# A change to a kernel

A Trainium2 kernel in raw Bass. Each change is traced through the code before it is run; then its result is given, and at the end why.

## The inputs

From the reference program:

~~~python
D_MODEL = 1024
BATCH = 1
SEQ = 2048
DEPTH = 2
DEC_BATCH = 8
DEC_SEQ = 16
PAST_LEN = 128
CHUNK = 64
N_PAST_CHUNKS = 8
PAST_BAND = N_PAST_CHUNKS * CHUNK
BAND = (N_PAST_CHUNKS + 1) * CHUNK
MIX_WIDTH = 3 * D_MODEL // 4
X_WIDTH = D_MODEL // 4
D_INNER = MIX_WIDTH + X_WIDTH
HD_A = 64
H_A = MIX_WIDTH // HD_A
REL_CLIP = 128
DK_B = 128
DV_B = 128
H_B = MIX_WIDTH // DK_B
H_X = 4
HD_X = X_WIDTH // H_X
N_MEM = 256
N_MIXERS = 2
N_A = (DEPTH + 1) // 2
N_B = DEPTH // 2
D_PROJ = 3 * MIX_WIDTH + X_WIDTH + D_INNER
EPS = 1e-6
NEG = -1e30
F32 = jnp.float32
kernel_name = 'hybrid_streaming_encoder_step'
_drawn_inputs = setup_inputs
def setup_inputs(seed: int = 0) -> dict:
    key = jax.random.key(seed)
    ks = jax.random.split(key, 18)
    band_len = min(PAST_BAND, PAST_LEN)
    def nrm(k, shape, s=1.0):
        return s * jax.random.normal(k, shape, F32)
    return {
        'x_prompt': nrm(ks[0], (BATCH, SEQ, D_MODEL)),
        'x_sample': nrm(ks[1], (DEC_BATCH, DEC_SEQ, D_MODEL)),
        'cache_a_k': nrm(ks[2], (N_A, DEC_BATCH, band_len, H_A, HD_A)),
        'cache_a_v': nrm(ks[3], (N_A, DEC_BATCH, band_len, H_A, HD_A)),
        'state_b': nrm(ks[4], (N_B, DEC_BATCH, H_B, DK_B, DV_B), 0.3),
        'cache_mem_k': nrm(ks[5], (DEPTH, DEC_BATCH, N_MEM, H_X, HD_X)),
        'cache_mem_v': nrm(ks[6], (DEPTH, DEC_BATCH, N_MEM, H_X, HD_X)),
        'mem_prompt': nrm(ks[7], (BATCH, N_MEM, D_MODEL)),
        'ln_g': 1.0 + nrm(ks[8], (DEPTH, D_MODEL), 0.02),
        'w_in': nrm(ks[9], (DEPTH, D_MODEL, D_PROJ), D_MODEL ** -0.5),
        'w_out': nrm(ks[10], (DEPTH, D_INNER, D_MODEL), D_INNER ** -0.5),
        'rel_bias_table': nrm(ks[11], (N_A, H_A, 2 * REL_CLIP + 1), 0.5),
        'lower_bounds': nrm(ks[12], (N_B, MIX_WIDTH)),
        'hgrn_norm_g': 1.0 + nrm(ks[13], (N_B, MIX_WIDTH), 0.02),
        'mem_norm_g': 1.0 + nrm(ks[14], (DEPTH, D_MODEL), 0.02),
        'w_mem_kv': nrm(ks[15], (DEPTH, D_MODEL, 2 * X_WIDTH), D_MODEL ** -0.5),
        'final_g': 1.0 + nrm(ks[16], (D_MODEL,), 0.02),
    }
def setup_inputs(seed=0):
    import zlib
    import numpy as np
    out = dict(_drawn_inputs(seed))
    spreads = {}
    factors = {'hgrn_norm_g': 6.024, 'mem_norm_g': 2.773, 'final_g': 2.858}
    for name, (base, spread) in spreads.items():
        noise = np.random.default_rng([zlib.crc32(name.encode()), seed]).standard_normal(out[name].shape)
        drawn = base * np.exp(spread * noise) if base else spread * noise
        out[name] = __import__('jax').numpy.asarray(drawn.astype(out[name].dtype))
    for name, factor in factors.items():
        out[name] = (out[name] * factor).astype(out[name].dtype)
    return out
~~~

## The kernel

This version passes the check below. Parts that the changes do not touch are left out, as marked.

~~~python
from contextlib import ExitStack
import concourse.bass as bass
from concourse import mybir
F32 = mybir.dt.float32
F32R = mybir.dt.float32r
U32 = mybir.dt.uint32
ALU = mybir.AluOpType
ACT = mybir.ActivationFunctionType
AX_X = mybir.AxisListType.X
P = 128
D = 1024
KD = D // P
# ... lines 13 to 16 left out
SB, SL = 8, 16
MIX = 768
MG = MIX // P
# ... lines 20 to 23 left out
NG = (3 * MIX + XW + D) // P
# ... lines 25 to 32 left out
PASSES, TERMS, WPAIRS = NT // 4, 7, NG // 2
STEPS = TERMS * WPAIRS
ORDER = [0, 1, 2] + list(range(GG // 2, NG // 2)) + list(range(3, GG // 2))
def place(step):
    p, r = divmod(step, STEPS)
# ... lines 38 to 70 left out
class Semaphores:
    def __init__(self, nc, software):
        self.nc, self.held, self.ctx, self._software = nc, [], ExitStack(), software
    def __enter__(self):
        return self
    def __call__(self, name):
        self.held.append(self.ctx.enter_context(self.nc.semaphore(name)))
        return self.held[-1]
    def software(self, name):
        return self._software.enter_context(self.nc.semaphore(name))
# ... lines 81 to 91 left out
        last = [n for n in numbers if n + 1 not in numbers]
# ... lines 93 to 95 left out
        self.sem, self.loads = sem(name), []
# ... lines 97 to 101 left out
class Keep:
# ... lines 103 to 106 left out
    def borrow(self, sb_in):
        with ExitStack() as shadow:
            self.wkv = [sb_in(shadow)(f"bg_wkvb{i}", [P, 2, 2 * XW]) for i in (2, 3)]
# ... lines 110 to 112 left out
class Early:
    COUNT, TILES = 5, [TS, 0, 1, 2, 3]
    def __init__(self, nc, sem, sb_far, small, w_in, neg_half):
        x4 = sb_far("np_x4", [P, 4, D])
        self.x = [sb_far("np_xs", [P, D])[:]] + [x4[:, i] for i in range(4)]
# ... lines 118 to 120 left out
        self.junk = sb_far("np_junk", [P, D], mybir.dt.bfloat16)
# ... lines 122 to 130 left out
    def mean(self, nc, dve, t):
        dve.wait_ge(self.s_sq, t + 1)
        nc.vector.tensor_scalar(self.ms[:, t:t + 1], self.ss[:, t:t + 1], 1.0 / D, EPS, ALU.mult, ALU.add).then_inc(self.s_ms, 1)
# ... lines 134 to 144 left out
class Opening:
    RING = 5
    SWIDE = 2 * P + P
    def __init__(self, sem, sb, far):
        sb("pb_hold0", [P, (KD - 1) * D])
# ... lines 150 to 152 left out
        sb("pb_hold1", [P, (KD - 1) * D + MG * self.RING * P])
        self.vring = sb("pb_v", [P, self.RING, MIX])
# ... lines 155 to 159 left out
        self.HELD = self.RING * MIX + 2 * KD * P + MG * P + 2 * P + MG * P + KD * P
# ... lines 161 to 177 left out
    def load(self, sp, v, l, n):
# ... lines 179 to 182 left out
        def part(src, g, i):
            return src[:, SB * i:SB * (i + 1), g * P:(g + 1) * P]
        for at, to, src, done in ((0, self.raw[0], part(mk, 0, 0), self.s_raw[0]), (1, self.raw[1], part(mk, 0, 1), self.s_raw[0]),
# ... lines 186 to 188 left out
                                  (6, self.vspare[:, 2], part(mv, 1, 0), self.s_val[1]),
                                  (7, self.q[:], cols(GQ, MG), self.s_ldq), (8, self.xq[:], cols(GX, 2), self.s_ldq),
                                  (9, self.vT[:], cols(GV, MG), self.s_ldv),
                                  (10, self.gate[:, 0:2], cols(GG + MG, 2), self.s_ldg),
                                  (11, self.gate[:, 2:KD], cols(GG, MG), self.s_ldg),
                                  (12, self.k2, ak[:, :, 0:P], self.s_raw[2]), (13, self.v2, av[:, :, 0:P], self.s_val[2])):
# ... lines 195 to 201 stand in the diff
        self.qm = {m: sb(f"sm_q{m}", [P, MIX])[:] for m in (1, 2, 4, 8)}
# ... lines 203 to 210 stand in the diff
        self.qm[16], self.km[16] = (far(f"sm_{n}16", [P, MIX])[:] for n in "qk")
        self.qm[0], self.km[0], self.km[1], self.tm[1] = self.q, self.k, self.k, self.f
        self.s_ld, self.s_li, self.s_lx, self.s_lvals = (sem(f"sm_{n}") for n in ("ld", "li", "lx", "lvals"))
        self.s_lk = [sem(f"sm_lk{i}") for i in range(2)]
# ... lines 215 to 220 stand in the diff
        dve.wait_ge(self.s_ld, 48)
        nc.vector.tensor_tensor(self.qm[1], self.q, self.f, ALU.mult).then_inc(self.s_q1, 1)
    def step(self, nc, dve, i):
        m, two = 1 << (i - 1), self.two
        if i == 1:
            dve.wait_ge(self.s_q1, 1)
# ... lines 227 to 229 left out
        n = MIX // (2 * m)
# ... lines 231 to 245 left out
class Halves:
# ... lines 247 to 254 left out
    def slot(self, i, sb, shadowed):
        n, l = HALF + (SHALF if i < TERMS else 0), self.l
        self.hi[i] = sb(f"x{l}_hi{i}", [P, 4, n], F32R)
        with ExitStack() as shadow:
            self.sum[i] = shadowed(shadow)(f"x{l}_sum{i}", [P, 4, n])
        self.lo[i] = sb(f"x{l}_lo{i}", [P, 4, n], F32R)
    def raws(self, sb, shadowed):
        l = self.l
        with ExitStack() as shadow:
            self.raw0 = {(r, h): shadowed(shadow)(f"x{l}_raw0{r}{h}", [P, 4, HALF + SHALF]) for r in range(2) for h in range(2)}
# ... lines 265 to 295 left out
class Terms:
# ... lines 297 to 300 left out
    def __init__(self, sem, l, w_in, tsum):
# ... lines 302 to 307 left out
        self.s_dve, self.s_pool, self.s_hi, self.s_lo, self.s_mm, self.s_free = (
# ... lines 309 to 311 left out
    def raws(self, buf, ahead):
        self.raw.append(buf)
        self.first.append(ahead)
        ahead.loads = [(buf[:], self.pairs[ORDER[len(self.raw) - 1]])]
    def term(self, j, sb, shadowed):
        l = self.l
        self.hi[j] = sb(f"pj{l}_wh{j}", [P, 4, P], F32R)
        with ExitStack() as shadow:
            self.sum[j] = shadowed(shadow)(f"pj{l}_wt{j}", [P, 4, P])
# ... lines 321 to 337 left out
    def freed(self, eng, step):
        old = step - TERMS
        if 0 <= old < self.whole:
            eng.wait_ge(self.s_mm, old + 1)
# ... lines 342 to 350 left out
        on, done = (nc.vector, self.s_dve) if j in self.ON_DVE else (nc.gpsimd, self.s_pool)
# ... lines 352 to 368 left out
    def high(self, nc, act, step):
        p, c, j = place(step)
        wait(act, self.s_mm, step - TERMS + 1)
# ... lines 372 to 385 left out
class Room:
# ... lines 387 to 390 left out
    def more(self, l, sb):
        self.out.append(sb(f"pj{l}_out2", [P, 2, self.WIDE]))
# ... lines 393 to 397 left out
        self.eng, self.sem, self.n = eng, sem, 0
# ... lines 399 to 402 left out
def hybrid_encoder(nc, x_prompt, x_sample, cache_a_k, cache_a_v, state_b, cache_mem_k, cache_mem_v, mem_prompt,
                   ln_g, w_in, w_out, rel_bias_table, lower_bounds, hgrn_norm_g, mem_norm_g, w_mem_kv, final_g,
                   y_prompt, y_sample, a_k_prompt, a_v_prompt, b_state_prompt, mem_k_prompt, mem_v_prompt,
                   a_k_sample, a_v_sample, b_state_sample):
    top = ExitStack()
    with top, nc.allow_non_contiguous_dma(reason="channel vectors onto partitions, and the small bias table"):
        def dram(name, shape):
            return nc.dram_tensor(name, shape, F32, kind="Internal").ap()
        def sb_in(ctx):
            return lambda name, shape, dt=F32: ctx.enter_context(nc.sbuf_tensor(name, shape, dt))
        def sb_far_in(ctx):
            return lambda name, shape, dt=F32: ctx.enter_context(nc.sbuf_tensor(name, shape, dt, side="right"))
        def ps_in(ctx):
            return lambda name, shape, dt=F32: ctx.enter_context(nc.psum_tensor(name, shape, dt))
        software = top.enter_context(ExitStack())
        sb = sb_in(top)
        proj = dram("proj", (NG, P, NTOK))
        kgate = dram("kgate", (MG, P, NTOK))
        x_mid = dram("x_mid", (NT + 1, P, D))
# ... lines 422 to 431 left out
        seqmask = sb("seqmask", [P, SB])
# ... lines 433 to 440 left out
        band = ExitStack()
        sem_band = band.enter_context(Semaphores(nc, software))
        with ExitStack() as ctx:
            with Semaphores(nc, software) as sem:
                sb0 = sb_in(ctx)
                with ExitStack() as shadow:
                    opening = Opening(sem_band, sb_in(shadow), sb_far_in(shadow))
                with ExitStack() as shadow:
                    keep = Keep(sem, sb_in(shadow))
# ... lines 450 to 463 left out
        with Semaphores(nc, software) as sem3, ExitStack() as memory:
            with ExitStack() as outer:
                with Semaphores(nc, software) as sem1:
                    with ExitStack() as shadow:
                        early = Early(nc, sem1, sb_far_in(shadow), small, w_in, neg_half)
# ... lines 469 to 471 left out
                    with ExitStack() as shadow:
                        samp = Sample(sem2, sb_in(shadow), sb_far_in(shadow))
                    with ExitStack() as ctx:
# ... lines 475 to 480 left out
                        nat1 = far1("pj1_nat1", [P, D])
                        far1("pj1_wraw0_held", [P, KD, 2 * P])
                        far1("np_junk_held", [P, D], mybir.dt.bfloat16)
                        room.junk = early.junk
                        x.raws(sb1, sb_in)
                        room.nat = [sb1("pj1_nat0", [P, D]), nat1]
# ... lines 487 to 494 left out
                        for i in (1, 2, 0, 4, 5, 6):
                            x.slot(i, sb1, sb_in)
                        sb1("pj1_shift1", [P, 16])
                        for j in range(1, TERMS):
                            w.term(j, sb1, sb_in)
                        room.sums(1, sb1)
                        room.more(1, sb1)
                        project(nc, 1, sem1, ps_in, locals(), x, w, lambda t: x_mid[t], proj, None, room, early, samp, None)
                woh = sb_in(memory)("woh1", [P, KD, D], F32R)
                with ExitStack() as shadow:
                    wor = sb_in(shadow)("wor1", [P, KD, D])
                wol = sb_in(memory)("wol1", [P, KD, D], F32R)
                o_s = sb_far_in(memory)("o_s1", [P, D])
                ahead = Next(sem3, sb_in(memory))
                sample_mix(nc, sem2, sb_in, sb_far_in, ps_in, locals(), o_s, woh, wol, wor, samp, ahead)
            prompt_hgrn(nc, 1, sem3, sb_in, ps_in, locals(), o_s, woh, wol, wor, ahead)
def begin(nc, sem, sb_in, ps_in, v, x, w, x_of, keep):
    ident, g_ln, g_mem, g_hgrn, lb, lb1 = (v[n] for n in ("ident", "g_ln", "g_mem", "g_hgrn", "lb", "lb1"))
    neg_half, seqmask, mem_kT, mem_v, ext_row = (v[n] for n in ("neg_half", "seqmask", "mem_kT", "mem_v", "ext_row"))
    extv, kv, s_row, s_out = keep.extv, keep.kv, keep.s_row, keep.s_out
# ... lines 515 to 538 left out
    with ExitStack() as ctx:
        sb, ps = sb_in(ctx), ps_in(ctx)
        gall = sb("bg_gall", [44, P])
        tab = sb("bg_tab", [HA, 2 * CLIP + 1])
        xt = [sb(f"bg_x{i}", [P, D]) for i in range(RING)]
        sq = sb("bg_sq", [P, D], mybir.dt.bfloat16)
# ... lines 545 to 550 left out
        with nc.Block() as block:
# ... lines 552 to 644 left out
            def _(pool):
# ... lines 646 to 651 left out
                link(nc.gpsimd.affine_select(out=seqmask[:], in_=seqmask[:], compare_op=ALU.is_ge, fill=0.0,
                                             base=0, pattern=[[-SL, SB]], channel_multiplier=1))
                link(nc.gpsimd.affine_select(out=seqmask[:], in_=seqmask[:], compare_op=ALU.is_ge, fill=0.0,
                                             base=SL - 1, pattern=[[SL, SB]], channel_multiplier=-1))
# ... lines 656 to 659 left out
            def _(dve):
                link = Chain(dve, c_dve)
                def mean(s):
                    dve.wait_ge(s_sq, s + 1)
                    nc.vector.tensor_scalar(ms[:, s:s + 1], ss[:, s:s + 1], 1.0 / D, EPS, ALU.mult, ALU.add).then_inc(s_ms, 1)
# ... lines 665 to 778 left out
def project(nc, l, sem, ps_in, v, x, w, x_of, proj, keep, room, early, samp, opening):
    ident, g_ln, neg_half = v["ident"], v["g_ln"], v["neg_half"]
    ALL, TILES = PASSES * STEPS, 4 * (PASSES - 1)
    s_cp, s_cb, s_sig, s_post = (sem(f"pj{l}_{n}") for n in ("cp", "cb", "sig", "post"))
    s_mm = w.s_mm
    s_st = samp.s_store if l else opening.s_st
    s_st2 = samp.s_store2 if l else None
# ... lines 786 to 818 left out
    with ExitStack() as ctx:
        ps = ps_in(ctx)
        if room is None:
            room, sb = Room(), v["sb_in"](ctx)
            with ExitStack() as shadow:
                room.last = v["sb_in"](shadow)(f"pj{l}_sig_last", [P, 2, room.WIDE])
            room.nat = [sb(f"pj{l}_nat{i}", [P, D]) for i in range(2)]
            room.outs(l, sb)
            room.junk = sb(f"pj{l}_junk", [P, D], mybir.dt.bfloat16)
# ... lines 828 to 852 left out
        else:
            last = PASSES * WPAIRS - 1
            samp.stores = [stored(max(q for q in range(last + 1) if q % NOUT == i)) for i in range(NOUT)]
            samp.stores2 = [gates_stored(last + 1, b) for b in range(2)]
        with nc.Block() as block:
            @block.sync
            def _(sp):
# ... lines 860 to 876 left out
                def load_sample(c, j):
                    tok = slice(SEQ, NTOK)
                    if (c, j) == (1, 2):
# ... lines 880 to 885 left out
                        sp.wait_ge(s_mm, STEPS * (PASSES - 1))
                    for at, buf, src, s_in in (((1, 2), samp.q, proj[GQ:GQ + MG, :, tok], samp.s_ld),
                                               ((1, 5), samp.f, proj[GK:GK + MG, :, tok], samp.s_ld),
                                               ((2, 2), samp.k, v["kgate"][:, :, tok], samp.s_ld),
                                               ((2, 5), samp.iT, proj[GV:GV + MG, :, tok], samp.s_li),
                                               ((3, 2), samp.xq[:].rearrange("p g n -> p (g n)"), proj[GX:GX + 2, :, tok], samp.s_lx)):
                        if (c, j) == at:
                            sp.dma_start(buf.rearrange("p (h n) -> p h n", n=P), src.rearrange("g p n -> p g n")).then_inc(s_in, 16)
                    if 3 < c < 8 and j in (2, 5):
                        i = 2 * (c - 4) + j // 4
                        mk = v["cache_mem_k"][l].rearrange("b (t p) h d -> p (b t) (h d)", p=P)
                        sp.dma_start(samp.raw[:, 2 * i:2 * i + 2], mk[:, 2 * i:2 * i + 2]).then_inc(samp.s_lk[i // 4], 16)
                def load_band(c, j):
                    if (c, j) == (2, 2):
# ... lines 900 to 902 left out
                        sp.wait_ge(s_mm, STEPS * (PASSES - 1))
# ... lines 904 to 919 left out
                for t in range(ALL + 2 * TERMS):
                    step = t - 1 + TERMS
                    if t >= 1 and STEPS <= step < ALL and not kept(step):
                        w.fetch(sp, step)
                    step = t - 3 + TERMS
                    if t >= 3 and step < STEPS:
                        w.keep(sp, step)
                    if t >= 9 and (t - 9) % TERMS == 0 and pair(t - 9) < PASSES * WPAIRS and not each(pair(t - 9)):
                        store(pair(t - 9))
                    if t >= LATER and (t - LATER) % TERMS == 0 and pair(t - LATER) < PASSES * WPAIRS and each(pair(t - LATER)):
# ... lines 930 to 935 stand in the diff
            def _(pool):
                def load_raw(c):
                    pool.wait_ge(w.s_dve, len(w.ON_DVE) * (c - 1))
                    pool.wait_ge(w.s_pool, len(w.ON_POOL) * (c - 1))
                    if TERMS * (c - 2) < w.whole:
                        pool.wait_ge(w.s_mm, TERMS * (c - 2) + 5)
                    else:
# ... lines 943 to 955 left out
                for t in range(ALL):
                    step = t - 1 + TERMS
                    if t >= 1 and step < STEPS and step % TERMS in w.ON_POOL:
# ... lines 959 to 975 left out
            def _(act):
                def copy(step):
                    q, j = divmod(step, TERMS)
                    n = x.width(q // WPAIRS)
                    act.wait_ge(s_mm, step + 1)
# ... lines 981 to 1029 left out
                for t in range(ALL + 2 * TERMS):
                    if l == 0 and STEPS <= t < STEPS + TERMS * HA and t % TERMS == 2:
                        keep.widen(act, v["ext"], v["ext_row"], (t - STEPS) // TERMS)
                    if t >= 1 and t - 1 < ALL and (t - 1) % TERMS in (0, 1, 3):
# ... lines 1034 to 1037 left out
                    if t >= 2 and w.whole <= step < STEPS:
                        w.high(nc, act, step)
                    step = t - 3 + TERMS
                    if STEPS <= step < ALL and not kept(step):
# ... lines 1042 to 1047 left out
                    if p < PASSES - 1:
# ... lines 1049 to 1056 left out
                        for at, term in ((2, 2), (3, 3), (4, 4), (5, 5), (6, 6)):
                            if (c, j) == (WPAIRS - 1, at):
                                act.wait_ge(s_mm, STEPS * (p + 1) - TERMS + term - 1)
                                x.high(nc, act, p + 1, term)
                    if l and p == PASSES - 1 and j == 5 and 6 <= c < 6 + samp.STEPS:
                        samp.carry(nc, act, c - 5)
            @block.vector
            def _(dve):
                def combine(step):
                    q, j = divmod(step, TERMS)
                    n = x.width(q // WPAIRS)
                    dve.wait_ge(s_mm, step + 1)
# ... lines 1069 to 1106 left out
                def first_low(t):
                    if LOWS[t] in x.SUMS:
                        dve.wait_ge(s_mm, t)
# ... lines 1110 to 1132 left out
                for t in range(ALL + 2 * TERMS):
                    if t >= 1 and t - 1 < ALL and (t - 1) % TERMS in (2, 3, 4, 6):
# ... lines 1135 to 1138 left out
                    if t >= 1 and step < STEPS and step % TERMS in w.ON_DVE:
                        w.add(nc, dve, step)
                    step = t - 5 + TERMS
                    if t >= 5 and w.whole <= step < STEPS:
# ... lines 1143 to 1146 left out
                    if STEPS <= step < ALL and not kept(step):
# ... lines 1148 to 1153 left out
                    if p < PASSES - 1:
                        i = 4 * p + c // 2
                        if c in (1, 3, 5, 7) and j == 3:
                            dve.wait_ge(s_sq, i + 1)
                            nc.vector.tensor_scalar(ms[:, i:i + 1], ss[:, i:i + 1], 1.0 / D, EPS, ALU.mult, ALU.add).then_inc(s_ms, 1)
# ... lines 1159 to 1176 left out
                    if l and p == PASSES - 1 and (c, j) == (5, 5):
                        samp.product(nc, dve)
                    if l and p == PASSES - 1 and j == 5 and 6 <= c < 6 + samp.STEPS:
                        samp.step(nc, dve, c - 5)
            @block.tensor
            def _(pe):
# ... lines 1183 to 1209 left out
                for step in range(ALL):
# ... lines 1211 to 1228 left out
                    if step < w.whole:
# ... lines 1230 to 1232 left out
                        ins.then_inc(s_mm, 1)
# ... lines 1234 to 1241 left out
                    ins.then_inc(s_mm, 1)
# ... lines 1243 to 1247 left out
class Next:
    MASKED, BLK = 6, P // 4
    ROWS, LATE_ROWS = (0, 1, 2, 3, 6, 7, 4, 5), (6, 7)
    def __init__(self, sem, sb):
        self.s_out, self.s_wl = sem("sm_out"), sem("hg_wl")
        self.q, self.f, self.k = (sb(f"hg_{n}", [P, MIX]) for n in ("q", "f", "k"))
# ... lines 1254 to 1256 left out
        self.masks = sb("hg_masks", [P, self.MASKED, P])
        self.own = sb("hg_own", [P, self.MASKED, self.BLK])
# ... lines 1259 to 1272 left out
        sp.dma_start(self.gate[:, 3:KD:4], self.cols(proj, GG + MG, 2, t)).then_inc(self.s_ldg, 16)
def sample_mix(nc, sem, sb_in, sb_far_in, ps_in, v, o_s, woh, wol, wor, samp, ahead):
    ident, proj, seqmask, neg_half = v["ident"], v["proj"], v["seqmask"], v["neg_half"]
    l, LEVELS, QUADS, QR, H3 = 1, 5, 4, 32, MG // 2
    ROWS, PLAIN_ROWS = Next.ROWS, (4, 5)
    EARLY, ON_ACT = (0, 1), (2, 3)
# ... lines 1279 to 1286 stand in the diff
    s_qz, s_kz, s_o, s_kv, s_dec, s_dep, s_new = (sem(f"sm_{n}") for n in ("qz", "kz", "o", "kv", "dec", "dep", "new"))
    s_sq, s_ms, s_rs, s_rx, s_wh, s_wl, s_wlp = (sem(f"sm_{n}") for n in ("sq", "ms", "rs", "rx", "wh", "wl", "wlp"))
    with ExitStack() as ctx:
        sb, ps = sb_in(ctx), ps_in(ctx)
        q, k, iT, qm, km, tm = samp.q, samp.k, samp.iT, samp.qm, samp.km, samp.tm
        far = sb_far_in(ctx)
        kT = [far("sm_kT1", [P, 2, SB * P])]
        far("sm_pad2", [P, D])
        far("sm_steps_held", [P, 3 * MIX + MIX * 15 // 16])
# ... lines 1296 to 1303 stand in the diff
        offs = sb("sm_offs", [P, 512])
        pt = [sb(f"sm_pt{u}", [P, 512]) for u in range(HX)]
        mn, tot, rx = (sb(f"sm_{n}", [P, HX]) for n in ("mn", "tot", "rx"))
        qz = [sb(f"sm_qz{i}", [P, SB * P]) for i in range(2)]
        seen = sb("sm_se", [P, HX, 512])
        se = [seen[:, u] for u in range(HX)]
        vals = sb("sm_vals", [P, 2 * SB, XW])
        kT.insert(0, sb("sm_kT0", [P, 2, SB * P]))
        wraw = [wor[:, k] for k in ROWS]
        XA = ps("sm_X", [P, 4 * 512])
        X = [XA[:, 512 * i:512 * (i + 1)] for i in range(4)]
# ... lines 1315 to 1324 left out
        def gain(k):
            return v["g_hgrn"][:, k:k + 1] if k < MG else 1.0
        with nc.Block() as block:
            @block.sync
            def _(sp):
                for i in range(3):
                    sp.wait_ge(samp.s_store[i], samp.stores[i])
# ... lines 1332 to 1343 stand in the diff
                ahead.load_values(sp, proj, 0)
                ahead.load_queries(sp, proj, 0)
                for h in range(MG):
                    sp.wait_ge(s_new, h + 1)
                    sp.dma_start(v["b_state_sample"][0, :, h].rearrange("b k v -> k b v"), st[:, :, h]).then_inc(s_out, 16)
            @block.gpsimd
            def _(pool):
# ... lines 1351 to 1369 left out
                for i in range(LEVELS, Next.MASKED):
# ... lines 1371 to 1374 left out
                link(nc.gpsimd.tensor_tensor(ahead.own[:], masks[:, :, 0:Next.BLK], masks[:, :, Next.BLK:2 * Next.BLK], ALU.add))
                for b in (2, 3):
                    link(nc.gpsimd.tensor_tensor(ahead.own[:], ahead.own[:], masks[:, :, b * Next.BLK:(b + 1) * Next.BLK], ALU.add))
                def weights_low(r):
                    pool.wait_ge(s_wh, r + 1)
                    nc.gpsimd.tensor_tensor(wol[:, ROWS[r]], wraw[r], woh[:, ROWS[r]].bitcast(F32), ALU.subtract).then_inc(s_wlp, 1)
# ... lines 1381 to 1387 left out
            def _(pe):
# ... lines 1389 to 1419 left out
                def scores(u):
                    if u == 0:
                        pe.wait_ge(s_lx, 16)
                        pe.wait_ge(s_ke, SB)
# ... lines 1424 to 1439 left out
                def values(u):
# ... lines 1441 to 1443 left out
                    col = MIX + u * HD
# ... lines 1445 to 1450 left out
                def output(h):
# ... lines 1452 to 1456 left out
                    pe.wait_ge(s_ls[h], 16)
                    nc.tensor.matmul(OB[:, hs], am[:, hs], inat[:, hs], start=True, stop=False)
                    for b in (0, 2, 4, 6, 1, 3, 5, 7):
                        rows = slice(QR * (b // 2), QR * (b // 2 + 1))
                        at = b * P + QR * (b // 2)
                        ins = nc.tensor.matmul(OB[rows, hs], qz[h % 2][:, at:at + QR], st[:, b, h], start=False,
                                               stop=(b % 2 == 1))
                    ins.then_inc(s_o, 1)
                def sums(h):
# ... lines 1466 to 1470 left out
                    for b in range(SB):
                        rows = slice(QR * (b // 2), QR * (b // 2 + 1))
                        ins = nc.tensor.matmul(sums_of(h)[:, b // 2, b % 2 * P:(b % 2 + 1) * P], kz[h % 2][rows, b % 2],
# ... lines 1474 to 1490 left out
                for b in range(4, SB):
# ... lines 1492 to 1518 left out
            def _(dve):
# ... lines 1520 to 1533 left out
                def spread_queries(h):
                    wait(dve, s_o, h - 1)
                    nc.vector.tensor_copy(bass.AP(qz[h % 2][:].tensor, 0, [[SB * P, P], [P + SL, SB], [1, SL]]),
                                          qm[16][:, h * P:(h + 1) * P].rearrange("p (b n) -> p b n", n=SL)).then_inc(s_qz, 1)
                def spread_keys(h):
                    wait(dve, s_kv, h - 1)
                    nc.vector.tensor_tensor(kz[h % 2][:], knat[:, h * P:(h + 1) * P].unsqueeze(1).to_broadcast([P, 2, P]),
                                            ind[:].unsqueeze(2).to_broadcast([P, 2, P]), ALU.mult).then_inc(s_kz, 1)
                def decay_early(h):
                    dve.wait_ge(s_o, h + 1)
                    nc.vector.tensor_tensor(st[:, :, h], st[:, :, h], tm[16][:, h * SB:(h + 1) * SB].unsqueeze(2).to_broadcast([P, SB, P]),
                                            ALU.mult).then_inc(s_dep, 1)
                def update(h):
                    dve.wait_ge(s_kv, h + 1)
                    if h < 4:
# ... lines 1549 to 1552 left out
                        mine = st[:, :, h].rearrange("p (qd two) n -> p qd two n", two=2)
# ... lines 1554 to 1557 left out
                    for b in range(SB):
                        ins = nc.vector.scalar_tensor_tensor(out=st[:, b, h], in0=st[:, b, h], scalar=tm[16][:, h * SB + b:h * SB + b + 1],
# ... lines 1560 to 1562 left out
                def weights_low(r):
                    k = ROWS[r]
                    dve.wait_ge(s_wh, r + 1)
                    nc.vector.scalar_tensor_tensor(out=wol[:, k], in0=wraw[r], scalar=gain(k), in1=woh[:, k].bitcast(F32),
# ... lines 1567 to 1607 left out
                nc.vector.tensor_tensor(o_s[:, MIX:D].rearrange("p (h d) -> p h d", d=HD),
                                        OB[:, MIX:D].rearrange("p (h d) -> p h d", d=HD),
# ... lines 1610 to 1617 left out
            def _(act):
# ... lines 1619 to 1632 left out
                def decay(h):
                    act.wait_ge(s_o, h + 1)
                    for b in range(SB):
                        ins = nc.scalar.activation(st[:, b, h], st[:, b, h], ACT.Copy, scale=tm[16][:, h * SB + b:h * SB + b + 1])
# ... lines 1637 to 1643 left out
                def weights_high(r):
                    k = ROWS[r]
                    act.wait_ge(s_lw[r], 16)
                    act.wait_ge(s_sc, HX)
                    nc.scalar.activation(woh[:, k], wraw[r], ACT.Copy, scale=gain(k)).then_inc(s_wh, 1)
                six_copy(inat, s_ti, s_ia)
                six_copy(knat, s_tk, s_ka)
                for b in range(SB):
# ... lines 1652 to 1671 left out
def prompt_band(nc, l, sem, sb_in, sb_far_in, ps_in, v, early, opening):
    ident, proj, mem_kT, mem_v, seqmask = (v[n] for n in ("ident", "proj", "mem_kT", "mem_v", "seqmask"))
    PAIRS, RING, LOW = KD, Opening.RING, 3
    TILES = NT + 1
# ... lines 1676 to 1694 left out
    with ExitStack() as ctx:
        sb, ps = sb_in(ctx), ps_in(ctx)
        with ExitStack() as over:
            wraw = sb_in(over)("pb_wraw", [P, KD, D])
        wol = sb("pb_wol", [P, KD, D], F32R)
        yh1 = sb("pb_yh1", [P, KD, P], F32R)
        with ExitStack() as over:
            y1 = sb_in(over)("pb_y1", [P, KD, P])
        yl1 = sb("pb_yl1", [P, KD, P], F32R)
        with ExitStack() as over:
            sb_in(over)("pb_woh_held", [P, 4, D])
            wspare = sb_in(over)("pb_kT1", [P, 4, 512])
        woh = sb("pb_woh", [P, KD, D], F32R)
# ... lines 1708 to 1715 left out
        xt = [sb(f"pb_x{i}", [P, D]) for i in range(2)]
# ... lines 1717 to 1725 left out
        with ExitStack() as over:
# ... lines 1727 to 1788 left out
        with nc.Block() as block:
            @block.sync
            def _(sp):
# ... lines 1792 to 1809 left out
                def cached(bufs, src, g, s_in):
                    n = 2 * SB // len(bufs) if len(bufs) == 2 else SB
# ... lines 1812 to 1825 left out
                def load_weights(k):
                    sp.dma_start(wraw[:, k], v["w_out"][l, k * P:(k + 1) * P]).then_inc(s_w[k], 16)
# ... lines 1828 to 1840 left out
                cached(VALS[1][1:], mv[:, SB:2 * SB], group_of(0, 1) - MG, s_val[1])
# ... lines 1842 to 2181 left out
            def _(dve):
                def low_min(u, h):
# ... lines 2184 to 2192 left out
                    elif T == 0:
                        if p == XP and h == 0:
                            dve.wait_ge(s_sb, 32 * SB)
# ... lines 2196 to 2229 left out
                def values_high(T):
# ... lines 2231 to 2233 left out
                    nc.vector.tensor_copy(vring[:, T % RING, 384:MIX], (TP if T < 2 else SC[1])[:, 512:896]).then_inc(s_vd, 1)
                def keys_out_high(n, dst):
                    dve.wait_ge(s_tk, n + 1)
                    nc.vector.tensor_copy(dst[:, 384:MIX], TP[:, 512:896]).then_inc(s_tkd, 1)
                def weights_low(i):
                    k = FIRST[i]
                    dve.wait_ge(s_wh, i + 1)
                    nc.vector.tensor_tensor(wol[:, k], wraw[:, k], woh[:, k].bitcast(F32), ALU.subtract
# ... lines 2242 to 2333 left out
            def _(act):
# ... lines 2335 to 2368 left out
                def weights_high(i):
                    k = FIRST[i]
                    act.wait_ge(s_w[k], 16)
                    nc.scalar.copy(woh[:, k], wraw[:, k]).then_inc(s_wh, 1)
# ... lines 2373 to 2429 left out
def prompt_hgrn(nc, l, sem, sb_in, ps_in, v, o_s, woh, wol, wor, ahead):
    ident, proj, mem_kT, mem_v, neg_half = (v[n] for n in ("ident", "proj", "mem_kT", "mem_v", "neg_half"))
    LEVELS, MASKED, STEPS, CHUNKS, LATE, BLK = 8, Next.MASKED, 7, 2 * KD, 11, Next.BLK
# ... lines 2433 to 2438 left out
    s_q1, s_st, s_ca, s_lv, s_cp, s_c6, s_c7, s_full, s_low = (
        sem(f"hg_{n}") for n in ("q1", "st", "ca", "lv", "cp", "c6", "c7", "full", "low"))
    s_tv, s_ia, s_id, s_kn, s_kna, s_knd, s_kv, s_state = (
        sem(f"hg_{n}") for n in ("tv", "ia", "id", "kn", "kna", "knd", "kv", "state"))
# ... lines 2443 to 2447 left out
    with ExitStack() as ctx:
        sb, ps = sb_in(ctx), ps_in(ctx)
        q, f, k, tT, gt, xq, masks = ahead.q, ahead.f, ahead.k, ahead.vT, ahead.gate, ahead.xq, ahead.own
        qm = {m: sb(f"hg_q{m}", [P, MIX]) for m in (1, 2, 4, 8, 16, 32, 64, 128)}
        km = {m: sb(f"hg_k{m}", [P, MIX]) for m in (2, 4, 8, 16, 32, 64, 128)}
        tm = {m: sb(f"hg_t{m}", [P, MIX // m]) for m in (2, 4, 8, 16, 32, 64, 128)}
        qm[0], km[0], km[1], tm[1] = q, k, k, f
        am = sb("hg_a", [P, MIX])
        near = sb("hg_near", [P, MG * BLK])
        inat = [sb(f"hg_inat{i}", [P, MIX]) for i in range(2)]
        knat = sb("hg_knat", [P, 2, 512])
        st = sb("hg_state", [P, MIX])
        xt = [sb(f"hg_x{i}", [P, D]) for i in range(2)]
# ... lines 2461 to 2464 left out
        o = sb("hg_o", [P, MIX])
        junk = sb("hg_junk", [P, D], mybir.dt.bfloat16)
# ... lines 2467 to 2471 left out
        fg = sb("hg_fg", [P, D])
# ... lines 2473 to 2490 left out
        for t in range(NT + 1):
            for what in (order_of(t) if t < NT else [("kv", 0), ("kv", 1)]):
                place_of[t, what] = len(owner)
                owner.append((t, what))
# ... lines 2495 to 2498 left out
        def blocks(a):
            return a.rearrange("p (h n) -> p h n", n=BLK)
        with nc.Block() as block:
            @block.sync
            def _(sp):
# ... lines 2504 to 2509 left out
                def load_tile(t):
                    sp.wait_ge(s_lv, LEVELS * (t - 1) + 2)
                    sp.wait_ge(s_st, STEPS * (t - 1) + 1)
                    sp.wait_ge(s_ca, STEPS * (t - 1) + 1)
# ... lines 2514 to 2520 left out
                sp.dma_start(fg[:], bass.AP(v["final_g"].tensor, 0, [[0, P], [1, D]])).then_inc(s_ldf, 16)
# ... lines 2522 to 2538 left out
            def _(pool):
# ... lines 2540 to 2542 left out
                link(nc.gpsimd.memset(st[:], 0.0))
# ... lines 2544 to 2580 left out
                pool.dma_start(v["b_state_prompt"][0, 0].rearrange("h k v -> k h v"), three(st[:])).then_inc(s_stx[1], 16)
# ... lines 2582 to 2588 left out
            def _(pe):
                def claim(t, what):
                    n = place_of[t, what]
                    if n >= 3:
# ... lines 2593 to 2599 left out
                        elif before < MASKED:
                            pe.wait_ge(s_cp, MASKED * t0 + before + 1)
                        else:
                            pe.wait_ge(s_c6 if before == MASKED else s_c7, t0 + 1)
                    return SC[n % 3]
                def level(t, i):
# ... lines 2606 to 2610 left out
                    else:
                        pe.wait_ge(s_st, STEPS * t + i - 1)
                        pe.wait_ge(s_ca, STEPS * t + i - 1)
                    sc = claim(t, i)
                    for h in range(MG):
                        if i < MASKED:
                            for b in range(4):
                                own = slice(h * P + b * BLK, h * P + (b + 1) * BLK)
                                ins = nc.tensor.matmul(sc[b * BLK:(b + 1) * BLK, h * BLK:(h + 1) * BLK], km[m][:, own], qm[m][:, own],
                                                       start=True, stop=True)
                        elif i == MASKED:
                            for b in (0, 2):
                                left, right = (slice(h * P + (b + r) * BLK, h * P + (b + r + 1) * BLK) for r in range(2))
                                ins = nc.tensor.matmul(sc[b * BLK:(b + 1) * BLK, h * BLK:(h + 1) * BLK], km[m][:, left], qm[m][:, right],
                                                       start=True, stop=True)
                        else:
                            for b in range(2):
                                left = slice(h * P + b * BLK, h * P + (b + 1) * BLK)
                                ins = nc.tensor.matmul(sc[b * BLK:(b + 1) * BLK, h * 2 * BLK:(h + 1) * 2 * BLK], km[m][:, left],
                                                       qm[m][:, h * P + 2 * BLK:(h + 1) * P], start=True, stop=True)
# ... lines 2631 to 2699 left out
                def turn_keys(t):
                    pe.wait_ge(s_st, STEPS * t + STEPS)
                    pe.wait_ge(s_ca, STEPS * t + STEPS)
# ... lines 2703 to 2710 left out
                def outputs(t, c):
# ... lines 2712 to 2720 left out
                    for h, hs, at in heads_of(c):
                        nc.tensor.matmul(OB[c][:, at], am[:, hs], inat[t % 2][:, hs], start=True, stop=False)
                        ins = nc.tensor.matmul(OB[c][:, at], qm[128][:, hs], st[:, hs], start=False, stop=True)
# ... lines 2724 to 2730 left out
                for t in range(NT):
# ... lines 2732 to 2757 left out
                    if t == 0:
                        pe.wait_ge(ahead.s_wl, len(Next.LATE_ROWS))
# ... lines 2760 to 2780 left out
            def _(dve):
# ... lines 2782 to 2791 left out
                def state(t, c):
                    dve.wait_ge(s_kv, 2 * t + c + 1)
                    for h, hs, at in heads_of(c):
                        ins = nc.vector.scalar_tensor_tensor(out=st[:, hs], in0=st[:, hs], scalar=tm[128][:, h:h + 1],
# ... lines 2796 to 2824 left out
                def final_mean(job):
                    at = job % 2
                    dve.wait_ge(s_fsq, job + 1)
                    nc.vector.tensor_scalar(fm[:, at:at + 1], fs[:, at:at + 1], 1.0 / D, EPS, ALU.mult, ALU.add).then_inc(s_fms, 1)
# ... lines 2829 to 2837 left out
                def step(t, i):
                    m = 1 << (i - 1)
                    if i == 1:
                        dve.wait_ge(s_q1, t + 1)
                        wait(dve, s_ca, STEPS * t)
                    else:
                        dve.wait_ge(s_st, STEPS * t + i - 1)
                        dve.wait_ge(s_ca, STEPS * t + i - 1)
                    n = MIX // (2 * m)
# ... lines 2847 to 2852 left out
                def place(t, i):
                    dve.wait_ge(s_lv, LEVELS * t + i + 1)
                    if i:
                        dve.wait_ge(s_cp, MASKED * t + i)
# ... lines 2857 to 2859 left out
                    nc.vector.copy_predicated(blocks(near[:]), masks[:, i:i + 1].bitcast(U32).to_broadcast([P, MG, BLK]),
                                              blocks(SC[bank(t, i)][:, 0:MG * BLK])).then_inc(s_cp, 1)
                def copy_near(t):
                    dve.wait_ge(s_cp, MASKED * (t + 1))
                    for b in range(2, 4):
                        rows = slice(b * BLK, (b + 1) * BLK)
# ... lines 2866 to 2949 left out
            def _(act):
                def carry(t, i):
# ... lines 2952 to 2954 left out
                    else:
                        act.wait_ge(s_st, STEPS * t + i - 1)
                        act.wait_ge(s_ca, STEPS * t + i - 1)
                    nc.scalar.copy(two(qm[2 * m], m)[:, :, 0], two(qm[m], m)[:, :, 0])
                    nc.scalar.copy(two(km[2 * m], m)[:, :, 1], two(km[m], m)[:, :, 1]).then_inc(s_ca, 1)
                def values(t):
                    act.wait_ge(s_tv, t + 1)
                    nc.scalar.copy(inat[t % 2][:, 0:384], TP[:, 0:384]).then_inc(s_ia, 1)
                    nc.scalar.copy(inat[t % 2][:, 384:MIX], TP[:, 512:896]).then_inc(s_id, 1)
# ... lines 2964 to 2984 left out
                def copy_half(t):
                    act.wait_ge(s_lv, LEVELS * t + MASKED + 1)
# ... lines 2987 to 2991 left out
                def copy_far(t):
                    act.wait_ge(s_lv, LEVELS * (t + 1))
                    nc.scalar.copy(three(am[0:2 * BLK])[:, :, 2 * BLK:P],
                                   SC[bank(t, LEVELS - 1)][0:2 * BLK, 0:MG * 2 * BLK].rearrange("p (h n) -> p h n", h=MG)).then_inc(s_c7, 1)
                def copy_near(t):
                    act.wait_ge(s_cp, MASKED * (t + 1))
# ... lines 2998 to 3048 left out
def kernel(**inputs):
# ... lines 3050 to 3055 left out
    for name in _INS:
        a = _np.ascontiguousarray(inputs[name])
        arrays[f"in_{name}_dram"] = a
        args.append(nc.dram_tensor(f"in_{name}_dram", a.shape, _mybir.dt.from_np(a.dtype), kind="ExternalInput").ap())
    for i, shape in enumerate(_OUTS):
        args.append(nc.dram_tensor(f"out_{i}_dram", shape, F32, kind="ExternalOutput").ap())
# ... lines 3062 to 3064 left out
~~~

## The check

Each version is built for the chip and then run in the instruction-level simulator with its race detector on. The run must end, and the outputs must be finite and agree with the reference within bounds. A version can fail by a data race, a semaphore race, a deadlock, NaN or inf, wrong values, a read of memory that it has not written, or a refusal by the build. The simulator fills memory that was never written with NaN and refuses most reads of bytes that still belong to an earlier tile. The race detector takes semaphore waits and drains, with what follows from them, as order. Queue order serves between TensorE's matmuls and transposes, except in the row-tile case below; on another engine it does not order a compute instruction's write after an earlier compute instruction's read, whatever the distance. It also counts as data races, when nothing orders them, two engines on one PSUM bank and 32-partition quadrant, reads included; two matmuls from different row tiles of one tiling mode into one bank and quadrant; and two Pool instructions in which different Q7 cores both read or both write the same 16 partitions, the cores being counted from each operand's start partition. A wait on an engine's compute instruction covers its earlier compute instructions. Most reads of SBUF or PSUM bytes last written under another tensor's name are refused, padding included.

## Change 1, to the kernel above

~~~diff
--- before.py
+++ after.py
@@ -195,7 +195,7 @@
             if n == at:
                 sp.dma_start(to, src).then_inc(done, 16)
 class Sample:
-    STEPS = 4
+    STEPS, HEADS_AHEAD, ROWS_AHEAD = 4, 4, (6, 7)
     def __init__(self, sem, sb, far):
         self.ins = sb("sm_in", [P, 4, MIX])
         self.q, self.f, self.k, self.iT = (self.ins[:, i] for i in range(4))
@@ -203,8 +203,10 @@
         self.km = {m: sb(f"sm_k{m}", [P, MIX])[:] for m in (2, 4)}
         self.xq = sb("sm_xq", [P, 2, P])
         sb("sm_pad0", [P, 256])
-        sb("sm_hold", [P, 2 * KD * 512])
+        self.wor = sb("sm_wor", [P, KD, D])
         self.raw = sb("sm_raw", [P, 2 * SB, XW])
+        sb("sm_hold", [P, MG * P + 2 * P + KD * P + MG * P + 5 * MG * P - 1056])
+        self.state = sb("sm_state", [P, SB, MG, P])
         far("sm_pad1", [P, 4 * D])
         self.km[8] = far("sm_k8", [P, MIX])[:]
         self.tm = {m: far(f"sm_t{m}", [P, MIX // m])[:] for m in (2, 4, 8, 16)}
@@ -215,6 +217,13 @@
         self.s_q1, self.s_st, self.s_ca = (sem(f"sm_{n}") for n in ("q1", "st", "ca"))
         self.s_store = [sem(f"pj1_st{i}") for i in range(3)]
         self.s_store2 = [sem(f"pj1_stg{i}") for i in range(2)]
+        self.s_ls = [sem(f"sm_ls{h}") for h in range(MG)]
+        self.s_lw = [sem(f"sm_lw{r}") for r in range(KD)]
+    def load_state(self, sp, v, h):
+        sp.dma_start(self.state[:, :, h], v["state_b"][0, :, h].rearrange("b k v -> k b v")).then_inc(self.s_ls[h], 16)
+    def load_row(self, sp, v, r):
+        k = Next.ROWS[r]
+        sp.dma_start(self.wor[:, k], v["w_out"][1, k * P:(k + 1) * P]).then_inc(self.s_lw[r], 16)
     def two(self, a, width):
         return a.rearrange("p (n two m) -> p n two m", two=2, m=width)
     def product(self, nc, dve):
@@ -930,6 +939,13 @@
                         store(pair(t - LATER))
                     if l and place(t)[0] == PASSES - 1:
                         load_sample(*place(t)[1:])
+                    if l and t == ALL:
+                        sp.wait_ge(s_mm, ALL - 6)
+                        for r in samp.ROWS_AHEAD:
+                            samp.load_row(sp, v, r)
+                        sp.wait_ge(s_mm, ALL - 3)
+                        for h in range(samp.HEADS_AHEAD):
+                            samp.load_state(sp, v, h)
                     if not l and place(t)[0] == PASSES - 1:
                         load_band(*place(t)[1:])
             @block.gpsimd
@@ -1279,8 +1295,7 @@
     s_out, s_offs = ahead.s_out, sem("sm_offs")
     s_ld, s_li, s_lx, s_lvals, s_lk = samp.s_ld, samp.s_li, samp.s_lx, samp.s_lvals, samp.s_lk
     s_q1, s_st, s_ca = samp.s_q1, samp.s_st, samp.s_ca
-    s_ls = [sem(f"sm_ls{h}") for h in range(MG)]
-    s_lw = [sem(f"sm_lw{r}") for r in range(KD)]
+    s_ls, s_lw = samp.s_ls, samp.s_lw
     c_pool, c_dve, s_lv, s_cp = (sem(f"sm_{n}") for n in ("cpool", "cdve", "lv", "cp"))
     s_ti, s_ia, s_tk, s_ka, s_kt, s_ke = (sem(f"sm_{n}") for n in ("ti", "ia", "tk", "ka", "kt", "ke"))
     s_sc, s_mn, s_exp, s_xt, s_xp, s_pv = (sem(f"sm_{n}") for n in ("sc", "mn", "exp", "xt", "xp", "pv"))
@@ -1296,8 +1311,10 @@
         raw, xq = samp.raw, samp.xq
         am, inat, knat = (sb(f"sm_{n}", [P, MIX]) for n in ("a", "inat", "knat"))
         masks = ahead.masks
-        st = sb("sm_state", [P, SB, MG, P])
-        kz = [sb(f"sm_kz{i}", [P, 2, P]) for i in range(2)]
+        kz = [sb("sm_kz0", [P, 2, P])]
+        st = samp.state
+        sb("sm_state_held", [P, SB, MG, P])
+        kz.append(sb("sm_kz1", [P, 2, P]))
         junk = sb("sm_junk", [P, P])
         ssq, ms, rs = (sb(f"sm_{n}", [P, MG]) for n in ("ssq", "ms", "rs"))
         ind, par = (sb(f"sm_{n}", [P, 2]) for n in ("ind", "par"))
@@ -1332,12 +1349,11 @@
                 for i in range(2):
                     sp.wait_ge(samp.s_store2[i], samp.stores2[i])
                 sp.dma_start(vals[:], v["cache_mem_v"][l].rearrange("b (t p) h d -> p (b t) (h d)", p=P)).then_inc(s_lvals, 16)
-                for h in range(MG):
-                    sp.dma_start(st[:, :, h], v["state_b"][0, :, h].rearrange("b k v -> k b v")).then_inc(s_ls[h], 16)
-                def load_row(r):
-                    sp.dma_start(wraw[r], v["w_out"][l, ROWS[r] * P:(ROWS[r] + 1) * P]).then_inc(s_lw[r], 16)
+                for h in range(samp.HEADS_AHEAD, MG):
+                    samp.load_state(sp, v, h)
                 for r in range(KD):
-                    load_row(r)
+                    if r not in samp.ROWS_AHEAD:
+                        samp.load_row(sp, v, r)
                 sp.wait_ge(s_ke, SB)
                 ahead.load_gate(sp, proj, TS)
                 ahead.load_tile(sp, proj, v["kgate"], 0)
~~~

### Trace

1. The diff, hunk by hunk.
 - Hunk 1: `Sample` gains `HEADS_AHEAD = 4` and `ROWS_AHEAD = (6, 7)`.
 - Hunk 2: `sm_hold` of 2\*KD\*512 floats becomes the real tensor `sm_wor` [P, KD, D]. After `sm_raw` come a new `sm_hold` and `sm_state` [P, SB, MG, P].
 - Hunk 3: `s_ls` (6) and `s_lw` (8) move into `Sample`. `load_state` and `load_row` are added, writing `self.state` and `self.wor`.
 - Hunk 4: at `t == ALL` in layer 1's `project`, SP waits on `s_mm` and issues rows 6, 7 and heads 0 to 3.
 - Hunk 5: `sample_mix` takes `s_ls, s_lw` from `samp`.
 - Hunk 6: `st = samp.state`, a reservation `sm_state_held`, and the `kz` tiles split around it.
 - Hunk 7: the remaining loads are heads 4, 5 and rows 0 to 5, through `samp`.

2. Names and operands. `load_state` uses `v["state_b"]` and `load_row` uses `v["w_out"][1, ...]`. Both calls receive `locals()` of `hybrid_encoder`, where these are parameters. `Next.ROWS` resolves at call time, after the module is read. These are fp32 DMAs from DRAM to SBUF on the SP queue with no cast, which is legal for HWDGE. For a state head the SBUF side keeps partitions in dim 0, then b, then v; each v run is 512 bytes. Nothing is illegal here.

3. Semaphore counts. Each head has its own `s_ls[h]`, incremented by 16 once: heads 0 to 3 in `project`, 4 and 5 by `range(samp.HEADS_AHEAD, MG)`. The PE waits `pe.wait_ge(s_ls[h], 16)`. Each row has its own `s_lw[r]`: 6 and 7 early, 0 to 5 by `if r not in samp.ROWS_AHEAD`. ACT waits `act.wait_ge(s_lw[r], 16)`. All fourteen reach 16 exactly once. They come from `sem2`, which `samp` already uses across both functions, so no wait is short and none can be met by another load's increments.

4. Does the loop reach `t == ALL`? It runs `range(ALL + 2 * TERMS)`, that is ALL to ALL+13 as well, so the branch is taken once. The waits are `ALL - 6` and `ALL - 3`. `s_mm` gets one `then_inc` per step up to ALL, so both are reachable. There is no deadlock from these two waits.

5. Address of `sm_wor`. Left side, bytes per partition: `sm_in` 4\*768\*4 = 12288; four q tiles 12288; `sm_k2`, `sm_k4` 6144; `sm_xq` 1024; `sm_pad0` 1024. The sum is 32768. `woh1` is 8\*1024\*4 = 32768, so `wor1` starts at +32768 too, if the two stacks share a base, as the old layout suggests. `sm_wor` and `wor1` are both 32768 bytes. They would be the same bytes under two names; `wol1` then covers them as well.

6. Do the early rows hit live data of the projection? ROWS[6] = 4 and ROWS[7] = 5, so the bytes are +49152 to +57344. Which x or w slot lies there depends on allocations left out (lines 475 to 494), so whether `s_mm >= ALL - 6` is the last reader's release is not decidable from printed lines. The same applies to the state heads and `ALL - 3`.

7. Address of `sm_state`. 32768 + 32768 + 16384 for `sm_raw` = 81920. The hold is 768 + 256 + 1024 + 768 + 3840 - 1056 = 5600 floats, 22400 bytes, giving +104320. The state takes 24576 bytes and ends at +128896. `sm_state_held` starts after `Next`, `sm_a`, `sm_inat`, `sm_knat` and `kz0`. Part of `Next` (lines 1254 to 1256) is left out, so equality of the two addresses stays open. The names, however, are consistent: `load_state` writes `samp.state`, and `st = samp.state` is what the matmul, decay and update touch. The held tensor is never written or read.

8. Is the same true of the weights? Writer, for all eight rows: `sp.dma_start(self.wor[:, k], ...)`, under the name `sm_wor`. Readers in `sample_mix`: `wraw = [wor[:, k] for k in ROWS]`, which the diff does not touch. Here `wor` is the function's parameter, bound by the caller to `wor = sb_in(shadow)("wor1", [P, KD, D])`. So `weights_high` executes `nc.scalar.activation(woh[:, k], wraw[r], ACT.Copy, scale=gain(k))`, reading `wor1`.

9. Who writes `wor1` before that read? Before the change it was `sp.dma_start(wraw[r], ...)`, the same name as the reader. That line is removed, and its replacement `samp.load_row(sp, v, r)` writes only `sm_wor`. No printed line writes `wor1` any more. For row 0, `act.wait_ge(s_lw[0], 16)` passes because the DMA landed, then ACT reads bytes last written as `sm_wor`. The check refuses such a read even at an identical address. If the addresses differed, the bytes would hold projection data or nothing under that name, which is also refused.

10. Could a left-out line rebind it? The hunk at 1296 to 1303 shows only `st` being rebound, and `wraw` is printed after it from `wor`. `weights_low`, on both DVE and Pool, reads `wraw[r]` as well, so the same fault stands on three engines. Its order after `s_wh` does not help.

11. Weighing. The read of `wraw` under `wor1` is certain on every schedule, starting from the first `weights_high`. A race of the early loads against the projection's last buffers is possible but hangs on lines not printed. It would be met sooner if real. The forecast is a refused read of bytes belonging to another tensor, at the weight rounding in `sample_mix`.

Verdict before the run: it reads memory that it has not written, or goes out of bounds (chance of passing: 6 in 100).

### Result

The version failed with a data race.

~~~text
RaceCondition: Single-core race (core 0)
WRITE(sm_ind) without proper synchronization with prior op WRITE(sm_state) that updates sm_ls0 to 16, but this WRITE only waited on sm_ls0 >= 0 since its last clear or decrement (4 increments before that are not counted). The prior op is SDMA packets on HWDGE queue of SP (qSPDynamicHW) engines 0,1,2,3,4,5,6,7,8,9,10,11,12,13,14,15 (#1136 on engine 0).
Prior Instruction I-22407 :  SP DMACopy wait:S[pj1_mm]>=389 out=[dt.float32@sm_state_set:[[6144, 128], [768, 8], [1, 128]]] in=[dt.float32@in_state_b_dram_set:[[128, 128], [98304, 8], [1, 128]]] queue=qSPDynamicHW mode=Copy oob_is_err=True cce_op=AluOpType.bypass single_packet=False ant_dge_precooked=True  update:S[sm_ls0]+=16
Current Instruction I-32751 : DVE TensorReduce out=[dt.float32@sm_ind_set:[[2, 128], [1, 2]]] in=[dt.float32@seqmask_set:[[8, 128], [1, 2], [2, 4]]] op=AluOpType.add axis=AxisListType.X  update:S[sm_cdve]++1
~~~

## Trying a fix

The SP load of a state head, released by `pj1_mm` >= 389, raises `sm_ls0`; DVE then writes `sm_ind` over `sm_state` without waiting for it. So `sm_state_held` does not cover the early tensor. `Sample` starts the state at 81920 + 22400 = 104320 bytes. In `sample_mix`, 65536, then `Next` (likely 5312 floats, counting `vT`, `gate`, `xq`), three MIX tiles and `sm_kz0` give 97024, 7296 short. The hunks with `sm_hold` and `sm_state_held` set this off. The repair needs 7296 bytes ahead of the reservation: `sm_kz1` and three `sm_pt` tiles supply 7168, a pad 128. Moving `sm_state` instead could strike live projection slots; a plain pad costs more space. Steps 8 to 10 hold too: `wor1` has no writer, so `wor` becomes `samp.wor` for both later functions.

~~~diff
--- before.py
+++ after.py
@@ -511,6 +511,5 @@
                         project(nc, 1, sem1, ps_in, locals(), x, w, lambda t: x_mid[t], proj, None, room, early, samp, None)
                 woh = sb_in(memory)("woh1", [P, KD, D], F32R)
-                with ExitStack() as shadow:
-                    wor = sb_in(shadow)("wor1", [P, KD, D])
+                wor = samp.wor
                 wol = sb_in(memory)("wol1", [P, KD, D], F32R)
                 o_s = sb_far_in(memory)("o_s1", [P, D])
@@ -1312,13 +1311,14 @@
         am, inat, knat = (sb(f"sm_{n}", [P, MIX]) for n in ("a", "inat", "knat"))
         masks = ahead.masks
-        kz = [sb("sm_kz0", [P, 2, P])]
+        kz = [sb(f"sm_kz{i}", [P, 2, P]) for i in range(2)]
+        pt = [sb(f"sm_pt{u}", [P, 512]) for u in range(HX - 1)]
+        sb("sm_state_gap", [P, 32])
         st = samp.state
         sb("sm_state_held", [P, SB, MG, P])
-        kz.append(sb("sm_kz1", [P, 2, P]))
         junk = sb("sm_junk", [P, P])
         ssq, ms, rs = (sb(f"sm_{n}", [P, MG]) for n in ("ssq", "ms", "rs"))
         ind, par = (sb(f"sm_{n}", [P, 2]) for n in ("ind", "par"))
         offs = sb("sm_offs", [P, 512])
-        pt = [sb(f"sm_pt{u}", [P, 512]) for u in range(HX)]
+        pt.append(sb(f"sm_pt{HX - 1}", [P, 512]))
         mn, tot, rx = (sb(f"sm_{n}", [P, HX]) for n in ("mn", "tot", "rx"))
         qz = [sb(f"sm_qz{i}", [P, SB * P]) for i in range(2)]
~~~

If `Next` is as counted, the reservation starts at 104320 and ends at 128896, exactly over `sm_state`, so `sm_ind` and all later tiles lie above it. Every weight row is then written and read as `sm_wor`. The left side grows by only 128 bytes. The main risk is a left-out tensor of `Next`, which would push the reservation too high; stores still in flight from the projection may also meet a moved tile. Chance of passing: 42 in 100.

The patched version passed the check.

The run confirms that the placement and the single name `samp.wor` pass together; neither hunk was tested alone, and the patched version was not run on a chip. The patch cures the fault without new order and keeps all early loads, for 128 bytes more on the left side. The size of `Next` was guessed at left-out lines; a pass does not prove 7296 exactly. Lowering `sm_hold` was another place.

## Why change 1 failed

The rule that decides the case comes from the check: between a DMA's write and a DVE write, only semaphore waits, drains and what follows from them give order. Before the change `st` was an ordinary tensor of `sample_mix`'s own stack, disjoint from `ind`, so no order between them was needed.

The second fault has its own rule, also from the check: most reads of bytes last written under another tensor's name are refused. Before the change the loads wrote `wraw[r]`, the name that the readers used. If `sm_wor` and `wor1` lie at one address, as step 5 reckons, the renaming moves no byte, and that part of the patch only satisfies the check.

A chip would be harmed by the overlap. The Trainium skill's DMA page makes the completion semaphore the available ordering, and two live tensors share bytes in either order (not run).

The trace in hindsight. Step 7 stopped short of the deciding sum. It computed +104320 for the state, then left "equality of the two addresses" open and moved to names, and step 11 did not weigh the placement at all. The held start could be estimated from the printed tiles and from the groups that `Opening` loads under like names, and even a rough sum falls well below the state's start. With the held start at 97024, `sm_ind` falls at 123232, which is 18912 bytes into `sm_state` and inside head 0 of batch 6, and the message names head 0's semaphore. The pass of the patched version, which fills that gap, supports the estimate without proving each size.

Step 11 ranked the `wor1` read first as "certain on every schedule". Certainty did not make it first: the run stopped at the `ind` write. Steps 8 to 10 read the names correctly, and that refusal is likely a second fault, which no run showed alone. The patched version does not have it, because `wor = samp.wor` gives readers and loader one name.

To carry over. When a tensor is allocated early at a hand-computed offset and a later placeholder reserves its bytes, add up both start addresses in bytes and compare them; then check that every reader uses the name the early load writes.
